# A change to a kernel

A Trainium2 kernel in Tile. Each change is traced through the code before it is run; then its result is given, and at the end why.

## The inputs

From the reference program:

~~~python
D_MODEL = 1024
BATCH = 1
SEQ = 256
DEPTH = 2
D_FF = 2816
EPS = 1e-6
Q_BLOCK = 128
NEG_INF = -1e30
MLA_HEADS = 8
MLA_NOPE_DIM = 64
MLA_ROPE_DIM = 32
MLA_V_DIM = 64
MLA_Q_RANK = 256
MLA_KV_RANK = 128
ROPE_BASE = 10000.0
DIFF_HEADS = 8
DIFF_HEAD_DIM = 32
POOL_WINDOWS = (2, 4, 8, 16)
POOL_GROUP = 128
POOL_WIDTH = POOL_GROUP * len(POOL_WINDOWS)
N_BRANCH = 3
BRANCH_WIDTH = 512
DIFF_QK = DIFF_HEADS * 2 * DIFF_HEAD_DIM
DIFF_V = DIFF_HEADS * 2 * DIFF_HEAD_DIM
GATE_WIDTH = N_BRANCH * D_MODEL
IN_SPLITS = (MLA_Q_RANK, MLA_KV_RANK, MLA_ROPE_DIM, DIFF_QK, DIFF_QK, DIFF_V, POOL_WIDTH, GATE_WIDTH)
IN_WIDTH = sum(IN_SPLITS)
kernel_name = "hybrid_mla_diffattn_pool_macaron"
~~~

The reference program's inputs, by name, type and shape:

~~~text
x: float32 [1, 256, 1024]
positions: int32 [1, 256]
ffn1_norm: float32 [2, 1024]
ffn1_w_gate: float32 [2, 1024, 2816]
ffn1_w_up: float32 [2, 1024, 2816]
ffn1_w_down: float32 [2, 2816, 1024]
mix_norm: float32 [2, 1024]
w_in: float32 [2, 1024, 5536]
mla_q_norm: float32 [2, 256]
mla_w_uq: float32 [2, 256, 768]
mla_kv_norm: float32 [2, 128]
mla_w_ukv: float32 [2, 128, 1024]
diff_lambda_q1: float32 [2, 32]
diff_lambda_k1: float32 [2, 32]
diff_lambda_q2: float32 [2, 32]
diff_lambda_k2: float32 [2, 32]
diff_subln: float32 [2, 64]
pool_w: float32 [2, 4, 128, 128]
pool_b: float32 [2, 4, 128]
pool_scale: float32 [2, 512]
w_branch: float32 [2, 3, 512, 1024]
w_out: float32 [2, 1024, 1024]
ffn2_norm: float32 [2, 1024]
ffn2_w_gate: float32 [2, 1024, 2816]
ffn2_w_up: float32 [2, 1024, 2816]
ffn2_w_down: float32 [2, 2816, 1024]
final_norm: float32 [1024]
~~~

## The kernel

This version passes the check below.

~~~python
import math
from contextlib import ExitStack
import numpy as np
import concourse.bass as bass
import concourse.tile as tile
from concourse import mybir
from concourse.masks import make_identity
from concourse._compat import with_exitstack
F32 = mybir.dt.float32
F32R = mybir.dt.float32r
I32 = mybir.dt.int32
AF = mybir.ActivationFunctionType
ALU = mybir.AluOpType
AX = mybir.AxisListType
P = 128
D = 1024
S = 256
DEPTH = 2
DFF = 2816
EPS = 1e-6
KD = D // P
KF = DFF // P
NH = 8
ROPE_HALF = 16
MLA_SCALE = 96.0 ** -0.5
DIFF_SCALE = 32.0 ** -0.5
NEG = -1e30
C_CQ, C_DQ, C_DK, C_DV, C_P, C_G = 0, 416, 928, 1440, 1952, 2464
SM_F1, SM_MX, SM_F2, SM_QN, SM_KVN, SM_SUB, SM_PB, SM_PS, SM_N = 0, 8, 16, 24, 26, 27, 28, 32, 36
SM_INV = SM_N * DEPTH
SM_RC = SM_INV + ROPE_HALF
SM_DS = SM_RC + 64
SM_SL = SM_DS + 4
SM_W = SM_SL + NH
def ffn_chunks():
    c = 0
    while c < DFF:
        n = min(512, DFF - c)
        yield c, n
        c += n
def plan():
    tiles = []
    def add(name, layer, k, nk, c, nc_):
        tiles.append((name, layer, k, nk, c, nc_))
    def ffn(layer, pre):
        for c, n in ffn_chunks():
            step = 4 if n == 512 else 8
            for w in ("gate", "up"):
                for k in range(0, KD, step):
                    add(f"{pre}_w_{w}", layer, k, step, c, n)
        for half in range(2):
            for k in range(0, KF, 4):
                add(f"{pre}_w_down", layer, k, min(4, KF - k), half * 512, 512)
    for l in range(DEPTH):
        ffn(l, "ffn1")
        for c, n in ((C_CQ, 416), (C_P, 512), (C_DQ, 512)):
            for k in (0, 4):
                add("w_in", l, k, 4, c, n)
        add("mla_w_uq", l, 0, 2, 0, 768)
        add("ukv", l, 0, 1, 0, 1024)
        for c in (C_DK, C_DV):
            for k in (0, 4):
                add("w_in", l, k, 4, c, 512)
        add("pool", l, 0, 4, 0, 128)
        for half in range(2):
            for i in range(3):
                for k in (0, 4):
                    add("w_in", l, k, 4, C_G + i * D + half * 512, 512)
        for half in range(2):
            for i in (2, 0, 1):
                add(f"w_branch{i}", l, 0, 4, half * 512, 512)
        for half in range(2):
            for k in (0, 4):
                add("w_out", l, k, 4, half * 512, 512)
        ffn(l, "ffn2")
    return tiles
@with_exitstack
def trunk(ctx, tc, x, positions, wall, small, lamrow, fnorm, out):
    nc = tc.nc
    offs, off = {}, 0
    for t in plan():
        offs[t] = off
        off += P * t[3] * t[5]
    const = ctx.enter_context(tc.tile_pool(name="const", bufs=1))
    wp = ctx.enter_context(tc.tile_pool(name="wp", bufs=3))
    s8 = ctx.enter_context(tc.tile_pool(name="s8", bufs=1))
    tp = ctx.enter_context(tc.tile_pool(name="tp", bufs=2))
    sp = ctx.enter_context(tc.tile_pool(name="sp", bufs=4))
    pa = ctx.enter_context(tc.tile_pool(name="pa", bufs=4, space=bass.MemoryType.PSUM))
    pt = ctx.enter_context(tc.tile_pool(name="pt", bufs=3, space=bass.MemoryType.PSUM))
    po = ctx.enter_context(tc.tile_pool(name="po", bufs=1, space=bass.MemoryType.PSUM))
    def acc():
        return pa.tile([P, 512], F32, tag="acc", name="acc")
    def trp():
        return pt.tile([P, 512], F32, tag="tr", name="tr")
    def big(shape, dt, name):
        return s8.tile(shape, dt, tag="s8", name=name, bufs=7)
    def big2(shape, dt, name):
        return s8.tile(shape, dt, tag="y", name=name, bufs=3)
    h = const.tile([P, 2, D], F32, name="h")
    ident = const.tile([P, P], F32, name="ident")
    sm = const.tile([P, SM_W], F32, name="sm")
    mhalf = const.tile([P, 16], F32, name="mhalf")
    def load_x(n):
        for t in range(2):
            nc.sync.dma_start(out=h[:, t, n * 512:(n + 1) * 512], in_=x[t * P:(t + 1) * P, n * 512:(n + 1) * 512])
    load_x(0)
    nc.scalar.dma_start(out=sm, in_=small)
    make_identity(nc, ident)
    nc.vector.memset(mhalf, -0.5)
    def col(l, at, n=1):
        return sm[:, l * SM_N + at:l * SM_N + at + n]
    def wsrc(spec):
        _, _, _, nk, _, n = spec
        return wall[offs[spec]:offs[spec] + P * nk * n].rearrange("(p k n) -> p k n", p=P, k=nk)
    def wraw(spec):
        raw = wp.tile([P, spec[3], spec[5]], F32, tag="raw", name="raw")
        nc.sync.dma_start(out=raw, in_=wsrc(spec))
        return raw
    def wsplit(spec):
        _, _, _, nk, _, n = spec
        raw = wp.tile([P, nk, n], F32, tag="raw", name="raw")
        hi = wp.tile([P, nk, n], F32R, tag="hi", name="hi")
        lo = wp.tile([P, nk, n], F32R, tag="lo", name="lo")
        first = offs[spec] < 2 * P * 2048
        step = 1 if first else nk
        for k in range(0, nk, step):
            ks = slice(k, k + step)
            nc.sync.dma_start(out=raw[:, ks], in_=wsrc(spec)[:, ks])
            if offs[spec] == 0 and k == 1:
                load_x(1)
        fl = lambda a: a.rearrange("p k n -> p (k n)")
        rawf, hif, lof = fl(raw), fl(hi), fl(lo)
        step = n if first else nk * n // 2
        for k in range(0, nk * n, step):
            ks = slice(k, k + step)
            nc.scalar.copy(out=hif[:, ks], in_=rawf[:, ks])
            nc.vector.tensor_tensor(out=lof[:, ks], in0=rawf[:, ks], in1=hif[:, ks].bitcast(F32), op=ALU.subtract)
        return hi, lo
    def mm3(ps, lh, ll, rh, rl, start, stop):
        nc.tensor.matmul(ps, lhsT=lh, rhs=rh, start=start, stop=False)
        nc.tensor.matmul(ps, lhsT=lh, rhs=rl, start=False, stop=False)
        nc.tensor.matmul(ps, lhsT=ll, rhs=rh, start=False, stop=stop)
    def gemm_tokens(specs, xh, xl, n, before=None):
        ps = [acc(), acc()]
        last = specs[-1][2] + specs[-1][3] - 1
        for i, spec in enumerate(specs):
            wh, wl = wsplit(spec)
            if before and i == len(specs) - 1:
                before()
            order = [(j, t) for j in range(spec[3]) for t in range(2)]
            if i == len(specs) - 1:
                order.sort(key=lambda jt: jt[1])
            for j, t in order:
                k = spec[2] + j
                if True:
                    tk = slice(t * P, (t + 1) * P)
                    mm3(ps[t][:, :n], xh(k)[:, tk], xl(k)[:, tk], wh[:, j, :], wl[:, j, :], k == 0, k == last)
        return ps
    def rsqrt_mean(dst, src, n):
        nc.vector.tensor_scalar(out=dst, in0=src, scalar1=1.0 / n, scalar2=EPS, op0=ALU.mult, op1=ALU.add)
        nc.gpsimd.tensor_tensor(out=dst, in0=dst, in1=mhalf[:, :dst.shape[1]], op=ALU.pow)
    class Norm:
        def __init__(self, l, at):
            self.l, self.at, self.second = l, at, False
            self.hi = big([P, KD, S], F32R, "uhi")
            self.lo = big([P, KD, S], F32R, "ulo")
            self.ss = sp.tile([P, 2, 2], F32, tag="ss", name="ss", bufs=2)
        def half(self, n, squares=True):
            for j in range(2):
                ps = trp()
                for i in range(2):
                    k = n * 4 + j * 2 + i
                    for t in range(2):
                        nc.tensor.transpose(
                            out=ps[:, (i * 2 + t) * P:(i * 2 + t + 1) * P],
                            in_=h[:, t, k * P:(k + 1) * P], identity=ident)
                for i in range(2):
                    k = n * 4 + j * 2 + i
                    g = col(self.l, self.at + k)
                    src = ps[:, i * S:(i + 1) * S]
                    nc.scalar.activation(out=self.hi[:, k, :], in_=src, func=AF.Identity, scale=g)
                    nc.vector.scalar_tensor_tensor(
                        out=self.lo[:, k, :], in0=src, scalar=g, in1=self.hi[:, k, :].bitcast(F32),
                        op0=ALU.mult, op1=ALU.subtract)
            if squares:
                self.squares(n)
        def squares(self, n):
            if self.second:
                for t in range(2):
                    sq = tp.tile([P, 512], F32, tag="C", name="sq")
                    hs = h[:, t, n * 512:(n + 1) * 512]
                    nc.gpsimd.tensor_tensor(out=sq, in0=hs, in1=hs, op=ALU.mult)
                    nc.vector.tensor_reduce(out=self.ss[:, n, t:t + 1], in_=sq, axis=AX.X, op=ALU.add)
                return
            for t in range(2):
                sq = tp.tile([P, 512], F32, tag="C", name="sq")
                nc.scalar.activation(out=sq, in_=h[:, t, n * 512:(n + 1) * 512], func=AF.Square,
                                     accum_out=self.ss[:, n, t:t + 1])
        def factor(self):
            self.r = sp.tile([P, 2], F32, tag="r", name="r", bufs=2)
            nc.vector.tensor_tensor(out=self.r, in0=self.ss[:, 0, :], in1=self.ss[:, 1, :], op=ALU.add)
            rsqrt_mean(self.r, self.r, D)
        def xh(self, k):
            return self.hi[:, k, :]
        def xl(self, k):
            return self.lo[:, k, :]
    def split_evac(hi, lo, src, scale=None):
        if scale is None:
            nc.scalar.copy(out=hi, in_=src)
            nc.vector.tensor_tensor(out=lo, in0=src, in1=hi.bitcast(F32), op=ALU.subtract)
        else:
            nc.scalar.activation(out=hi, in_=src, func=AF.Identity, scale=scale)
            nc.vector.scalar_tensor_tensor(out=lo, in0=src, scalar=scale, in1=hi.bitcast(F32),
                                           op0=ALU.mult, op1=ALU.subtract)
    def ffn(l, pre, u, following, midway=None):
        ghi = [big([P, 8, S], F32R, "ghi") for _ in range(3)]
        glo = [big2([P, 8, S], F32R, "glo") for _ in range(3)]
        for c, n in ffn_chunks():
            if c == 1024 and midway:
                midway(u.r)
            step = 4 if n == 512 else 8
            ks = range(0, KD, step)
            pg = gemm_tokens([(f"{pre}_w_gate", l, k, step, c, n) for k in ks], u.xh, u.xl, n,
                             (lambda: u.half(1, False)) if u.second else None)
            if c == 0:
                if u.second:
                    u.squares(0)
                    u.squares(1)
                    u.second = False
                u.factor()
            sg = [tp.tile([P, 512], F32, tag="B", name="sg") for _ in range(2)]
            for t in range(2):
                nc.scalar.activation(out=sg[t][:, :n], in_=pg[t][:, :n], func=AF.Silu, scale=u.r[:, t:t + 1])
            pu = gemm_tokens([(f"{pre}_w_up", l, k, step, c, n) for k in ks], u.xh, u.xl, n)
            g = [tp.tile([P, 512], F32, tag="A", name="g", bufs=4) for _ in range(2)]
            for t in range(2):
                nc.vector.scalar_tensor_tensor(out=g[t][:, :n], in0=pu[t][:, :n], scalar=u.r[:, t:t + 1],
                                               in1=sg[t][:, :n], op0=ALU.mult, op1=ALU.mult)
            for j in range(0, n // P, 2):
                ps = trp()
                for i in range(2):
                    for t in range(2):
                        nc.tensor.transpose(out=ps[:, (i * 2 + t) * P:(i * 2 + t + 1) * P],
                                            in_=g[t][:, (j + i) * P:(j + i + 1) * P], identity=ident)
                k = c // P + j
                split_evac(ghi[k // 8][:, k % 8:k % 8 + 2, :].rearrange("p k s -> p (k s)"),
                           glo[k // 8][:, k % 8:k % 8 + 2, :].rearrange("p k s -> p (k s)"), ps)
        nxt = following() if following else None
        for half in range(2):
            pd = gemm_tokens([(f"{pre}_w_down", l, k, min(4, KF - k), half * 512, 512) for k in range(0, KF, 4)],
                             lambda k: ghi[k // 8][:, k % 8, :], lambda k: glo[k // 8][:, k % 8, :], 512)
            for t in range(2):
                hs = h[:, t, half * 512:(half + 1) * 512]
                nc.vector.scalar_tensor_tensor(out=hs, in0=pd[t], scalar=0.5, in1=hs, op0=ALU.mult, op1=ALU.add)
            if nxt:
                nxt.half(half)
            elif l == DEPTH - 1 and pre == "ffn2":
                last_half(half)
        return nxt
    cosk = const.tile([P, 2, ROPE_HALF], F32, name="cosk")
    sink = const.tile([P, 2, ROPE_HALF], F32, name="sink")
    cosq = const.tile([P, 2, ROPE_HALF], F32, name="cosq")
    sinq = const.tile([P, 2, ROPE_HALF], F32, name="sinq")
    mask = const.tile([P, S], F32, name="mask")
    ndist = const.tile([P, 2, S], F32, name="ndist")
    neglam = const.tile([P, DEPTH], F32, name="neglam")
    subc = const.tile([P, DEPTH], F32, name="subc")
    groups = [(0, range(p, NH, 2), P) for p in range(2)]
    groups += [(1, range(p + 4 * j, p + 4 * j + 4, 2), S) for j in range(2) for p in range(2)]
    def tables(after):
        pi = sp.tile([P, 2], I32, tag="pi", name="pi", bufs=1)
        pr = tp.tile([P, S], I32, tag="C", name="pr")
        nc.gpsimd.tensor_copy(out=pi, in_=after)
        nc.gpsimd.tensor_copy(out=pr[:, :2], in_=after)
        nc.scalar.dma_start(out=pi, in_=positions.rearrange("b (t p) -> (b p) t", p=P))
        nc.scalar.dma_start(out=pr, in_=positions.broadcast_to([P, S]))
        part = big([P, 2, 2, S], F32, "part")
        ci = sp.tile([P, 2, 2], I32, tag="ci", name="ci", bufs=1)
        cf = sp.tile([P, 2, 2], F32, tag="cf", name="cf", bufs=1)
        ri = tp.tile([P, 2, S], I32, tag="C", name="ri")
        rf = tp.tile([P, 2, S], F32, tag="B", name="rf")
        for src, di, df in ((pi, ci, cf), (pr, ri, rf)):
            nc.vector.tensor_scalar(out=di[:, 0, :], in0=src, scalar1=12, scalar2=None, op0=ALU.arith_shift_right)
            nc.vector.tensor_scalar(out=di[:, 1, :], in0=src, scalar1=4095, scalar2=None, op0=ALU.bitwise_and)
            nc.vector.tensor_copy(out=df, in_=di)
        for t in range(2):
            nc.vector.tensor_scalar(out=part[:, t, 0, :], in0=rf[:, 0, :], scalar1=cf[:, 0, t:t + 1], scalar2=4096.0,
                                    op0=ALU.subtract, op1=ALU.mult)
            nc.vector.tensor_scalar(out=part[:, t, 1, :], in0=rf[:, 1, :], scalar1=cf[:, 1, t:t + 1], scalar2=None,
                                    op0=ALU.subtract)
            nc.vector.tensor_tensor(out=part[:, t, 0, :], in0=part[:, t, 0, :], in1=part[:, t, 1, :], op=ALU.add)
            nc.vector.scalar_tensor_tensor(out=ndist[:, t, :], in0=part[:, t, 0, :], scalar=-1.0, in1=part[:, t, 0, :],
                                           op0=ALU.mult, op1=ALU.min)
            nc.gpsimd.affine_select(out=ndist[:, t, :], in_=ndist[:, t, :], compare_op=ALU.is_ge, fill=-1e33,
                                    base=t * P, pattern=[[-1, S]], channel_multiplier=1)
        nc.gpsimd.memset(mask, 0.0)
        nc.gpsimd.affine_select(out=mask, in_=mask, compare_op=ALU.is_ge, fill=NEG,
                                base=P, pattern=[[-1, S]], channel_multiplier=1)
        pf = sp.tile([P, 2], F32, tag="pf", name="pf", bufs=1)
        nc.vector.tensor_copy(out=pf, in_=pi)
        ang = sp.tile([P, 2, ROPE_HALF], F32, tag="ang", name="ang", bufs=1)
        kk = sp.tile([P, 2, ROPE_HALF], F32, tag="kk", name="kk", bufs=1)
        for t in range(2):
            nc.vector.tensor_scalar(out=ang[:, t, :], in0=sm[:, SM_INV:SM_INV + ROPE_HALF], scalar1=pf[:, t:t + 1],
                                    scalar2=None, op0=ALU.mult)
        nc.vector.tensor_scalar(out=kk, in0=ang, scalar1=1.0 / (2.0 * math.pi), scalar2=12582912.0,
                                op0=ALU.mult, op1=ALU.add)
        nc.vector.tensor_scalar(out=kk, in0=kk, scalar1=-12582912.0, scalar2=None, op0=ALU.add)
        rest = 2.0 * math.pi
        for bits in (5, 13, 21, 40):
            c = math.floor(rest * 2.0 ** bits) / 2.0 ** bits if bits < 40 else rest
            rest -= c
            nc.vector.scalar_tensor_tensor(out=ang, in0=kk, scalar=-c, in1=ang, op0=ALU.mult, op1=ALU.add)
        lim = 3.1415925
        nc.vector.tensor_scalar(out=ang, in0=ang, scalar1=lim, scalar2=-lim, op0=ALU.min, op1=ALU.max)
        nc.scalar.activation(out=sink, in_=ang, func=AF.Sin)
        nc.scalar.activation(out=kk, in_=ang, func=AF.Abs)
        nc.vector.tensor_scalar(out=kk, in0=kk, scalar1=-1.0, scalar2=math.pi / 2, op0=ALU.mult, op1=ALU.add)
        nc.scalar.activation(out=cosk, in_=kk, func=AF.Sin)
        nc.vector.tensor_scalar(out=sinq, in0=sink, scalar1=MLA_SCALE, scalar2=None, op0=ALU.mult)
        nc.vector.tensor_scalar(out=cosq, in0=cosk, scalar1=MLA_SCALE, scalar2=None, op0=ALU.mult)
        lr = tp.tile([P, DEPTH, 4, 32], F32, tag="C", name="lr")
        nc.scalar.dma_start(out=lr.rearrange("p l f d -> p (l f d)"), in_=lamrow.broadcast_to([P, DEPTH * P]))
        lpr = tp.tile([P, DEPTH, 2, 32], F32, tag="C", name="lpr")
        nc.vector.tensor_tensor(out=lpr, in0=lr[:, :, 0::2, :], in1=lr[:, :, 1::2, :], op=ALU.mult)
        le = sp.tile([P, DEPTH, 2], F32, tag="le", name="le", bufs=1)
        nc.vector.tensor_reduce(out=le, in_=lpr, axis=AX.X, op=ALU.add)
        nc.scalar.activation(out=le, in_=le, func=AF.Exp)
        for l in range(DEPTH):
            li = 0.8 - 0.6 * math.exp(-0.3 * l)
            nc.vector.tensor_tensor(out=neglam[:, l:l + 1], in0=le[:, l, 1:2], in1=le[:, l, 0:1], op=ALU.subtract)
            nc.vector.tensor_scalar(out=neglam[:, l:l + 1], in0=neglam[:, l:l + 1], scalar1=-li, scalar2=None, op0=ALU.add)
            nc.vector.tensor_scalar(out=subc[:, l:l + 1], in0=col(l, SM_SUB), scalar1=1.0 - li, scalar2=None, op0=ALU.mult)
    def rope(eng, dst1, dst2, x1, x2, cos, sin, shape, out_shape=None):
        tmp = [sp.tile(shape, F32, tag="rt", name="rt", bufs=4) for _ in range(4)]
        eng.tensor_tensor(out=tmp[0], in0=x1, in1=cos, op=ALU.mult)
        eng.tensor_tensor(out=tmp[1], in0=x2, in1=sin, op=ALU.mult)
        eng.tensor_tensor(out=tmp[2], in0=x2, in1=cos, op=ALU.mult)
        eng.tensor_tensor(out=tmp[3], in0=x1, in1=sin, op=ALU.mult)
        b = [t.broadcast_to(out_shape) if out_shape else t for t in tmp]
        eng.tensor_tensor(out=dst1, in0=b[0], in1=b[1], op=ALU.subtract)
        eng.tensor_tensor(out=dst2, in0=b[2], in1=b[3], op=ALU.add)
    def mixing(l, u, following):
        wi = lambda c, n: [("w_in", l, k, 4, c, n) for k in (0, 4)]
        ps = gemm_tokens(wi(C_CQ, 416), u.xh, u.xl, 416)
        u.factor()
        dg = tp.tile([P, 2, P], F32, tag="C", name="dg")
        for t in range(2):
            nc.vector.tensor_scalar(out=dg[:, t, :], in0=ident, scalar1=u.r[:, t:t + 1], scalar2=None, op0=ALU.mult)
        prb = trp()
        nc.tensor.matmul(prb[:, :S], lhsT=ones, rhs=dg.rearrange("p t q -> p (t q)"), start=True, stop=True)
        rb = tp.tile([P, S], F32, tag="rb", name="rb", bufs=1)
        nc.vector.tensor_copy(out=rb, in_=prb[:, :S])
        sq2 = sp.tile([P, 2, 2], F32, tag="sq2", name="sq2", bufs=2)
        r2 = sp.tile([P, 2], F32, tag="r2", name="r2", bufs=2)
        nc.vector.tensor_tensor(out=r2, in0=u.r, in1=u.r, op=ALU.mult)
        for t in range(2):
            for i, (a, b) in enumerate(((0, 256), (256, 384))):
                sq = tp.tile([P, 512], F32, tag="C", name="sq")
                nc.scalar.activation(out=sq[:, :b - a], in_=ps[t][:, a:b], func=AF.Square,
                                     accum_out=sq2[:, t, i:i + 1])
            nc.vector.tensor_scalar(out=sq2[:, t, :], in0=sq2[:, t, :], scalar1=r2[:, t:t + 1], scalar2=None, op0=ALU.mult)
        nc.vector.tensor_scalar(out=sq2[:, :, 0], in0=sq2[:, :, 0], scalar1=1.0 / 256, scalar2=EPS, op0=ALU.mult, op1=ALU.add)
        nc.vector.tensor_scalar(out=sq2[:, :, 1], in0=sq2[:, :, 1], scalar1=1.0 / 128, scalar2=EPS, op0=ALU.mult, op1=ALU.add)
        sq2f = sq2.rearrange("p t i -> p (t i)")
        nc.gpsimd.tensor_tensor(out=sq2f, in0=sq2f, in1=mhalf[:, :4], op=ALU.pow)
        cs = []
        for t in range(2):
            nc.vector.tensor_scalar(out=sq2[:, t, :], in0=sq2[:, t, :], scalar1=u.r[:, t:t + 1], scalar2=None, op0=ALU.mult)
            c = tp.tile([P, 512], F32, tag="B", name="c")
            nc.vector.tensor_scalar(out=c[:, :256], in0=ps[t][:, :256], scalar1=sq2[:, t, 0:1], scalar2=None, op0=ALU.mult)
            nc.vector.tensor_scalar(out=c[:, 256:384], in0=ps[t][:, 256:384], scalar1=sq2[:, t, 1:2], scalar2=None, op0=ALU.mult)
            kr = sp.tile([P, 32], F32, tag="kr", name="kr", bufs=2)
            nc.vector.tensor_scalar(out=kr, in0=ps[t][:, 384:416], scalar1=u.r[:, t:t + 1], scalar2=None, op0=ALU.mult)
            krr = c[:, 384:512].rearrange("p (r d) -> p r d", r=4)
            rope(nc.gpsimd, krr[:, :, :16], krr[:, :, 16:], kr[:, :16], kr[:, 16:], cosk[:, t, :], sink[:, t, :], [P, 1, 16], [P, 4, 16])
            cs.append(c)
        cTh = tp.tile([P, 3, S], F32R, tag="cTh", name="cTh", bufs=1)
        cTl = tp.tile([P, 3, S], F32R, tag="cTl", name="cTl", bufs=1)
        q8 = big([P, 8, S], F32, "q8")
        k8 = big([P, 8, S], F32, "k8")
        qT, kT = q8[:96], k8[:96]
        d8 = big([P, 2, 4, S], F32, "d8")
        v8 = big([P, 2, 2, 512], F32, "v8")
        pp = big([P, 2, 4, S], F32, "pp")
        dqT, dkT = d8[:, 0], d8[:, 1]
        pT = pp[:, 0]
        def gemm_dims(c, evac):
            w = [wsplit(spec) for spec in wi(c, 512)]
            for j in range(2):
                ps = acc()
                for i in range(2):
                    m = j * 2 + i
                    for k in range(KD):
                        wh, wl = w[k // 4]
                        mm3(ps[:, i * S:(i + 1) * S], wh[:, k % 4, m * P:(m + 1) * P], wl[:, k % 4, m * P:(m + 1) * P],
                            u.xh(k), u.xl(k), k == 0, k == KD - 1)
                evac(j, ps.rearrange("p (i s) -> p i s", i=2))
        rbb = rb.rearrange("p (o s) -> p o s", o=1).broadcast_to([P, 2, S])
        def scaled(dst, const_):
            def evac(j, ps):
                for i in range(2):
                    nc.vector.scalar_tensor_tensor(out=dst[:, j * 2 + i, :], in0=ps[:, i, :], scalar=const_(j * 2 + i), in1=rb,
                                                   op0=ALU.mult, op1=ALU.mult)
            return evac
        yT = {}
        gemm_dims(C_P, scaled(pT, lambda j: 1.0))
        for j in range(2):
            ptr = trp()
            for i in range(2):
                for t in range(2):
                    nc.tensor.transpose(out=ptr[:, (i * 2 + t) * P:(i * 2 + t + 1) * P],
                                        in_=cs[t][:, (j * 2 + i) * P:(j * 2 + i + 1) * P], identity=ident)
            for i in range(2):
                src = ptr[:, i * S:(i + 1) * S]
                if j * 2 + i < 3:
                    split_evac(cTh[:, j * 2 + i, :], cTl[:, j * 2 + i, :], src, col(l, SM_QN + j * 2 + i))
                else:
                    for e, copy in enumerate((nc.scalar.copy, nc.vector.tensor_copy)):
                        copy(out=k8[64:96, 4 * e:4 * e + 4, :],
                             in_=src[64:96].rearrange("p (o s) -> p o s", o=1).broadcast_to([32, 4, S]))
        gemm_dims(C_DQ, scaled(dqT, lambda j: sm[:, SM_DS + j:SM_DS + j + 1]))
        qns = []
        uqh, uql = wsplit(("mla_w_uq", l, 0, 2, 0, 768))
        for t in range(2):
            cb = cosq[:, t:t + 1, :].broadcast_to([P, 4, 16])
            sb = sinq[:, t:t + 1, :].broadcast_to([P, 4, 16])
            for j in range(2):
                ps = acc()
                for k in range(2):
                    tk, cs_ = slice(t * P, (t + 1) * P), slice(j * 384, (j + 1) * 384)
                    mm3(ps[:, :384], cTh[:, k, tk], cTl[:, k, tk], uqh[:, k, cs_], uql[:, k, cs_], k == 0, k == 1)
                psv = ps[:, :384].rearrange("p (h d) -> p h d", d=96)
                qn = tp.tile([P, 4, 96], F32, tag="qn", name="qn", bufs=4)
                qns.append((t, j, qn))
                qr = sp.tile([P, 4, 32], F32, tag="qr", name="qr", bufs=2)
                nc.scalar.mul(out=qn[:, :, :64], in_=psv[:, :, :64], mul=MLA_SCALE)
                nc.vector.tensor_copy(out=qr, in_=psv[:, :, 64:])
                rope(nc.vector, qn[:, :, 64:80], qn[:, :, 80:], qr[:, :, :16], qr[:, :, 16:], cb, sb, [P, 4, 16])
        kvh, kvl = wsplit(("ukv", l, 0, 1, 0, 1024))
        for j in range(4):
            ps = acc()
            for i in range(2):
                m = j * 2 + i
                cs_ = slice(m * 64, (m + 1) * 64)
                mm3(ps[:64, i * S:(i + 1) * S], kvh[:, 0, cs_], kvl[:, 0, cs_], cTh[:, 2, :], cTl[:, 2, :], True, True)
            nc.vector.tensor_copy(out=kT[:64, 2 * j:2 * j + 2, :].rearrange("p i s -> p (i s)"), in_=ps[:64])
        for t in range(2):
            ps = acc()
            tk = slice(t * P, (t + 1) * P)
            mm3(ps, cTh[:, 2, tk], cTl[:, 2, tk], kvh[:, 0, 512:], kvl[:, 0, 512:], True, True)
            nc.scalar.copy(out=v8[:, 0, t, :], in_=ps)
        for t, j, qn in qns:
            ptr = trp()
            for i in range(4):
                nc.tensor.transpose(out=ptr[:96, i * P:(i + 1) * P], in_=qn[:, i, :], identity=ident)
            nc.vector.tensor_copy(out=qT[:, 4 * j:4 * j + 4, t * P:(t + 1) * P],
                                  in_=ptr[:96].rearrange("p (i q) -> p i q", i=4))
        def scores_mla(g):
            qt, hds, nk = groups[g]
            ps = trp()
            for i, hd in enumerate(hds):
                nc.tensor.matmul(ps[:, i * nk:(i + 1) * nk], lhsT=qT[:, hd, qt * P:(qt + 1) * P], rhs=kT[:, hd, :nk],
                                 start=True, stop=True)
            return ps
        def scores_diff(g, m):
            qt, hds, nk = groups[g]
            ps = trp()
            for i, hd in enumerate(hds):
                a = ((hd % 2) * 2 + m) * 32
                nc.tensor.matmul(ps[:, i * nk:(i + 1) * nk], lhsT=dqT[a:a + 32, hd // 2, qt * P:(qt + 1) * P],
                                 rhs=dkT[a:a + 32, hd // 2, :nk], start=True, stop=True)
            return ps
        def softmax(g, ps, bias, sums, slope):
            qt, hds, nk = groups[g]
            nh = len(hds)
            e = tp.tile([P, 512], F32, tag="A", name="e", bufs=4)
            mx = sp.tile([P, 4], F32, tag="mx", name="mx")
            for i in range(nh):
                sl = slice(i * nk, (i + 1) * nk)
                nc.vector.tensor_tensor_reduce(out=e[:, sl], in0=ps[:, sl], in1=bias, scale=-1.0, scalar=3e38,
                                               op0=ALU.add, op1=ALU.min, accum_out=mx[:, i:i + 1])
            if slope:
                nc.vector.tensor_tensor(out=mx[:, :nh], in0=mx[:, :nh], in1=sm[:, SM_SL + hds[0]:SM_SL + hds[-1] + 1:2],
                                        op=ALU.mult)
            for i, hd in enumerate(hds):
                sl = slice(i * nk, (i + 1) * nk)
                nc.scalar.activation(out=e[:, sl], in_=e[:, sl], func=AF.Exp, bias=mx[:, i:i + 1],
                                     scale=-(2.0 ** -(hd + 1)) if slope else -1.0, accum_out=sums[:, i:i + 1])
            return e
        def attend(g, e, v, o):
            qt, hds, nk = groups[g]
            ptr = trp()
            for j in range(4):
                nc.tensor.transpose(out=ptr[:, j * P:(j + 1) * P], in_=e[:, j * P:(j + 1) * P], identity=ident)
            eT = tp.tile([P, 512], F32, tag="C", name="eT")
            nc.vector.tensor_copy(out=eT, in_=ptr)
            nkt = nk // P
            for i, hd in enumerate(hds):
                for kt in range(nkt):
                    j = i * nkt + kt
                    nc.tensor.matmul(o[:, hd * 64:(hd + 1) * 64], lhsT=eT[:, j * P:(j + 1) * P],
                                     rhs=v[:, kt, hd * 64:(hd + 1) * 64], start=(kt == 0), stop=(kt == nkt - 1))
        def heads(ap):
            return ap.rearrange("p (h d) -> p h d", h=NH)
        def over64(ap):
            return ap.rearrange("p (h o) -> p h o", o=1).broadcast_to([P, NH, 64])
        def finish(branch, qt, o1, scale):
            y = yT[branch]
            ptr = trp()
            for j in range(4):
                nc.tensor.transpose(out=ptr[:, j * P:(j + 1) * P], in_=o1[:, j * P:(j + 1) * P], identity=ident)
            split_evac(y[:, 0, :, qt * P:(qt + 1) * P], y[:, 1, :, qt * P:(qt + 1) * P],
                       ptr.rearrange("p (j q) -> p j q", j=4), scale)
        def normalised(o, sums):
            rs = sp.tile([P, NH], F32, tag="rs", name="rs")
            nc.vector.reciprocal(out=rs, in_=sums)
            o1 = tp.tile([P, 512], F32, tag="B", name="o1")
            nc.vector.tensor_tensor(out=heads(o1), in0=heads(o), in1=over64(rs), op=ALU.mult)
            return o1
        yT[0] = big2([P, 2, 4, S], F32R, "y0")
        late = []
        for qt in range(2):
            o = po.tile([P, 512], F32, tag="o", name="o")
            sums = sp.tile([P, NH], F32, tag="sum", name="sums")
            for g in range(6):
                if groups[g][0] != qt:
                    continue
                _, hds, nk = groups[g]
                hs = slice(hds[0], hds[-1] + 1, 2)
                e = softmax(g, scores_mla(g), mask[:, S - nk:], sums[:, hs], False)
                attend(g, e, v8[:, 0], o)
            late.append((0, qt, normalised(o, sums), None))
            if qt == 1:
                finish(*late.pop(0))
        gemm_dims(C_DK, scaled(dkT, lambda j: 1.0))
        ps = gemm_tokens(wi(C_DV, 512), u.xh, u.xl, 512)
        for t in range(2):
            nc.scalar.activation(out=v8[:, 1, t, :], in_=ps[t], func=AF.Identity, scale=u.r[:, t:t + 1])
        finish(*late.pop(0))
        eng = nc.gpsimd
        for g in range(4):
            src = pT[:, g, :]
            for lev in range(g + 1):
                w = 1 << lev
                dst = pp[:, 1, (g % 2) * 2 + lev % 2, :]
                eng.tensor_tensor(out=dst[:, w:], in0=src[:, w:], in1=src[:, :S - w], op=ALU.add)
                eng.tensor_copy(out=dst[:, :w], in_=src[:, :w])
                src = dst
            w = 2 << g
            rc = sm[:, SM_RC + g * 16:SM_RC + (g + 1) * 16]
            eng.tensor_tensor(out=src[:, :16], in0=src[:, :16], in1=rc, op=ALU.mult)
            eng.tensor_tensor(out=pT[:, g, :16], in0=src[:, :16], in1=pT[:, g, :16], op=ALU.subtract)
            nc.vector.scalar_tensor_tensor(out=pT[:, g, 16:], in0=src[:, 16:], scalar=1.0 / w, in1=pT[:, g, 16:],
                                           op0=ALU.mult, op1=ALU.subtract)
        pw = wraw(("pool", l, 0, 4, 0, 128))
        yT[2] = big2([P, 2, 4, S], F32R, "y2")
        for j in range(2):
            ps = acc()
            for i in range(2):
                g = 2 * j + i
                nc.tensor.matmul(ps[:, i * S:(i + 1) * S], lhsT=pw[:, g, :], rhs=pT[:, g, :], start=True, stop=True)
            y = tp.tile([P, 2, S], F32, tag="C", name="yp")
            for i in range(2):
                g = 2 * j + i
                nc.vector.tensor_scalar(out=y[:, i, :], in0=ps[:, i * S:(i + 1) * S], scalar1=col(l, SM_PB + g),
                                        scalar2=col(l, SM_PS + g), op0=ALU.add, op1=ALU.mult)
            split_evac(yT[2][:, 0, 2 * j:2 * j + 2, :], yT[2][:, 1, 2 * j:2 * j + 2, :], y)
        yT[1] = big2([P, 2, 4, S], F32R, "y1")
        for qt in range(2):
            o = po.tile([P, 512], F32, tag="o", name="o")
            s0 = sp.tile([P, NH], F32, tag="sum", name="s0")
            s1 = sp.tile([P, NH], F32, tag="sum1", name="s1", bufs=2)
            for g in range(6):
                if groups[g][0] != qt:
                    continue
                _, hds, nk = groups[g]
                nh, sl2 = len(hds), slice(hds[0], hds[-1] + 1, 2)
                bs = ndist[:, qt, :nk]
                e0 = softmax(g, scores_diff(g, 0), bs, s0[:, sl2], True)
                e1 = softmax(g, scores_diff(g, 1), bs, s1[:, sl2], True)
                cf = sp.tile([P, 4], F32, tag="cfd", name="cfd")
                nc.vector.reciprocal(out=cf[:, :nh], in_=s1[:, sl2])
                nc.vector.scalar_tensor_tensor(out=cf[:, :nh], in0=s0[:, sl2], scalar=neglam[:, l:l + 1],
                                               in1=cf[:, :nh], op0=ALU.mult, op1=ALU.mult)
                for i in range(nh):
                    sl = slice(i * nk, (i + 1) * nk)
                    nc.vector.scalar_tensor_tensor(out=e0[:, sl], in0=e1[:, sl], scalar=cf[:, i:i + 1], in1=e0[:, sl],
                                                   op0=ALU.mult, op1=ALU.add)
                attend(g, e0, v8[:, 1], o)
            o1 = normalised(o, s0)
            sq = tp.tile([P, 512], F32, tag="C", name="sq")
            nc.gpsimd.tensor_tensor(out=sq, in0=o1, in1=o1, op=ALU.mult)
            hs = sp.tile([P, NH], F32, tag="hs", name="hs")
            nc.vector.tensor_reduce(out=hs, in_=heads(sq), axis=AX.X, op=ALU.add)
            rsqrt_mean(hs, hs, 64)
            nc.gpsimd.tensor_tensor(out=heads(o1), in0=heads(o1), in1=over64(hs), op=ALU.mult)
            late.append((1, qt, o1, subc[:, l:l + 1]))
            if qt == 1:
                finish(*late.pop(0))
        rh = sp.tile([P, 2], F32, tag="rh", name="rh", bufs=2)
        nc.vector.tensor_scalar(out=rh, in0=u.r, scalar1=0.5, scalar2=None, op0=ALU.mult)
        gate = [big([P, 2, D], F32, "gate") for _ in range(3)]
        for half in range(2):
            for i in range(3):
                ps = gemm_tokens(wi(C_G + i * D + half * 512, 512), u.xh, u.xl, 512)
                for t in range(2):
                    nc.scalar.activation(out=gate[i][:, t, half * 512:(half + 1) * 512], in_=ps[t], func=AF.Tanh,
                                         scale=rh[:, t:t + 1])
        def merged(half):
            for j in range(2):
                ptr = trp()
                for i in range(2):
                    for t in range(2):
                        nc.tensor.transpose(out=ptr[:, (i * 2 + t) * P:(i * 2 + t + 1) * P],
                                            in_=m[:, half, t, (2 * j + i) * P:(2 * j + i + 1) * P], identity=ident)
                split_evac(mT[half][:, 0, 2 * j:2 * j + 2, :].rearrange("p k s -> p (k s)"),
                           mT[half][:, 1, 2 * j:2 * j + 2, :].rearrange("p k s -> p (k s)"), ptr, 0.5)
        m = big([P, 2, 2, 512], F32, "m")
        mT = big([P, 2, 4, S], F32R, "mT0"), big([P, 2, 4, S], F32R, "mT1")
        for half in range(2):
            for n, i in enumerate((2, 0, 1)):
                while n == 2 and late:
                    finish(*late.pop(0))
                ps = gemm_tokens([(f"w_branch{i}", l, 0, 4, half * 512, 512)],
                                 lambda k: yT[i][:, 0, k, :], lambda k: yT[i][:, 1, k, :], 512)
                if half and n == 0:
                    merged(0)
                for t in range(2):
                    mh = m[:, half, t, :]
                    gt = gate[i][:, t, half * 512:(half + 1) * 512]
                    if n == 0:
                        nc.vector.scalar_tensor_tensor(out=mh, in0=gt, scalar=1.0, in1=ps[t], op0=ALU.add, op1=ALU.mult)
                    else:
                        tmp = tp.tile([P, 512], F32, tag="C", name="tmp")
                        nc.vector.scalar_tensor_tensor(out=tmp, in0=gt, scalar=1.0, in1=ps[t], op0=ALU.add, op1=ALU.mult)
                        nc.vector.tensor_tensor(out=mh, in0=mh, in1=tmp, op=ALU.add)
        nxt = following()
        for half in range(2):
            ps = gemm_tokens([("w_out", l, k, 4, half * 512, 512) for k in (0, 4)],
                             lambda k: mT[k // 4][:, 0, k % 4, :], lambda k: mT[k // 4][:, 1, k % 4, :], 512,
                             (lambda: merged(1)) if half == 0 else None)
            for t in range(2):
                hs = h[:, t, half * 512:(half + 1) * 512]
                nc.vector.tensor_tensor(out=hs, in0=ps[t], in1=hs, op=ALU.add)
            nxt.half(half)
        return nxt
    ones = const.tile([P, P], F32, name="ones")
    nc.vector.memset(ones, 1.0)
    hf = {}
    def last_half(n):
        if n == 0:
            hf["fn"] = big([P, D], F32, "fn")
            nc.scalar.dma_start(out=hf["fn"], in_=fnorm.broadcast_to([P, D]))
            hf["ss"] = sp.tile([P, 2, 2], F32, tag="ss", name="ss", bufs=2)
            hf["o"] = big([P, 2, D], F32, "of")
            hf["r"] = sp.tile([P, 2], F32, tag="r", name="r", bufs=2)
        ss, o = hf["ss"], hf["o"]
        ns = slice(n * 512, (n + 1) * 512)
        for t in range(2):
            sq = tp.tile([P, 512], F32, tag="C", name="sq")
            nc.scalar.activation(out=sq, in_=h[:, t, ns], func=AF.Square, accum_out=ss[:, n, t:t + 1])
        r = hf["r"]
        if n == 0:
            nc.vector.tensor_scalar(out=r, in0=ss[:, 0, :], scalar1=1.0 / D, scalar2=EPS, op0=ALU.mult, op1=ALU.add)
        else:
            nc.vector.scalar_tensor_tensor(out=r, in0=ss[:, 1, :], scalar=1.0 / D, in1=r, op0=ALU.mult, op1=ALU.add)
            nc.gpsimd.tensor_tensor(out=r, in0=r, in1=mhalf[:, :2], op=ALU.pow)
        for t in range(2):
            nc.vector.tensor_tensor(out=o[:, t, ns], in0=h[:, t, ns], in1=hf["fn"][:, ns], op=ALU.mult)
        if n == 1:
            for t in range(2):
                rt = r[:, t:t + 1]
                nc.vector.tensor_scalar(out=o[:, t, :512], in0=o[:, t, :512], scalar1=rt, scalar2=None, op0=ALU.mult)
                nc.scalar.activation(out=o[:, t, 512:], in_=o[:, t, 512:], func=AF.Identity, scale=rt)
                (nc.sync, nc.scalar)[t].dma_start(out=out[t * P:(t + 1) * P, :], in_=o[:, t, :])
    u = Norm(0, SM_F1)
    u.half(0, False)
    u.second = True
    for l in range(DEPTH):
        u = ffn(l, "ffn1", u, lambda: Norm(l, SM_MX), tables if l == 0 else None)
        u = mixing(l, u, lambda: Norm(l, SM_F2))
        u = ffn(l, "ffn2", u, (lambda: Norm(l + 1, SM_F1)) if l + 1 < DEPTH else None)
def packed_weights(inputs):
    arrays = {k: inputs[k] for k in ("ffn1_w_gate", "ffn1_w_up", "ffn1_w_down", "w_in", "mla_w_uq", "w_out",
                                     "ffn2_w_gate", "ffn2_w_up", "ffn2_w_down")}
    ukv = inputs["mla_w_ukv"].reshape(DEPTH, P, NH, 2, 64)
    arrays["ukv"] = ukv.transpose(0, 1, 3, 2, 4).reshape(DEPTH, P, 1024)
    arrays["pool"] = inputs["pool_w"].reshape(DEPTH, 4 * P, P)
    for i in range(3):
        arrays[f"w_branch{i}"] = inputs["w_branch"][:, i]
    parts = []
    for name, l, k, nk, c, n in plan():
        block = arrays[name][l, k * P:(k + nk) * P, c:c + n]
        parts.append(block.reshape(nk, P, n).transpose(1, 0, 2).reshape(-1))
    return np.concatenate(parts)
def packed_small(inputs):
    small = np.zeros((P, SM_W), np.float32)
    for l in range(DEPTH):
        b = l * SM_N
        for at, name in ((SM_F1, "ffn1_norm"), (SM_MX, "mix_norm"), (SM_F2, "ffn2_norm"), (SM_QN, "mla_q_norm"),
                         (SM_KVN, "mla_kv_norm"), (SM_PB, "pool_b"), (SM_PS, "pool_scale")):
            v = inputs[name][l].reshape(-1, P)
            small[:, b + at:b + at + v.shape[0]] = v.T
        small[:64, b + SM_SUB] = inputs["diff_subln"][l]
        small[64:, b + SM_SUB] = inputs["diff_subln"][l]
    small[:, SM_INV:SM_INV + ROPE_HALF] = np.float32(10000.0) ** (-np.arange(ROPE_HALF, dtype=np.float32) / ROPE_HALF)
    for j in range(4):
        small[:64, SM_DS + j] = np.float32(DIFF_SCALE) * np.float32(2.0) ** (2 * j + 1)
        small[64:, SM_DS + j] = np.float32(DIFF_SCALE) * np.float32(2.0) ** (2 * j + 2)
    small[:, SM_SL:SM_SL + NH] = np.float32(2.0) ** -np.arange(1, NH + 1)
    for g in range(4):
        small[:, SM_RC + g * 16:SM_RC + (g + 1) * 16] = np.float32(1) / np.minimum(np.arange(16) + 1, 2 << g).astype(np.float32)
    return small
def kernel(**inputs):
    import concourse.bacc as bacc
    from concourse.bass_utils import run_bass_kernel_spmd
    inputs = {k: np.asarray(v) for k, v in inputs.items()}
    arrays = {
        "x": np.ascontiguousarray(inputs["x"].reshape(S, D)),
        "positions": np.ascontiguousarray(inputs["positions"].reshape(1, S)),
        "wall": packed_weights(inputs),
        "small": packed_small(inputs),
        "lamrow": np.concatenate([inputs[f"diff_lambda_{n}"][l] for l in range(DEPTH) for n in ("q1", "k1", "q2", "k2")]).reshape(1, -1),
        "fnorm": np.ascontiguousarray(inputs["final_norm"].reshape(1, D)),
    }
    nc = bacc.Bacc("TRN2", target_bir_lowering=False, num_devices=1)
    aps = [nc.dram_tensor(k, a.shape, mybir.dt.from_np(a.dtype), kind="ExternalInput").ap() for k, a in arrays.items()]
    out = nc.dram_tensor("out", (S, D), F32, kind="ExternalOutput").ap()
    with tile.TileContext(nc) as tc:
        trunk(tc, *aps, out)
    r = run_bass_kernel_spmd(nc, [arrays], core_ids=[0])
    return r.results[0]["out"].reshape(1, S, D)
~~~

## The check

Each version is built for the chip and then run in the instruction-level simulator with its race detector on. The run must end, and the outputs must be finite and agree with the reference within bounds. A version can fail by a data race, a semaphore race, a deadlock, NaN or inf, wrong values, a read of memory that it has not written, or a refusal by the build. The simulator fills memory that was never written with NaN and refuses most reads of bytes that still belong to an earlier tile. Tile gives a tile its slot at its first write; tiles of one tag take their slots in the order in which the code first writes them, while other ready work may be reordered; a deadlock over slots is found when the kernel is built.

## Change 1, to the kernel above

~~~diff
--- before.py
+++ after.py
@@ -75,7 +75,7 @@
         ffn(l, "ffn2")
     return tiles
 @with_exitstack
-def trunk(ctx, tc, x, positions, wall, small, lamrow, fnorm, out):
+def trunk(ctx, tc, x, xt, positions, wall, small, lamrow, fnorm, out):
     nc = tc.nc
     offs, off = {}, 0
     for t in plan():
@@ -101,11 +101,8 @@
     ident = const.tile([P, P], F32, name="ident")
     sm = const.tile([P, SM_W], F32, name="sm")
     mhalf = const.tile([P, 16], F32, name="mhalf")
-    def load_x(n):
-        for t in range(2):
-            nc.sync.dma_start(out=h[:, t, n * 512:(n + 1) * 512], in_=x[t * P:(t + 1) * P, n * 512:(n + 1) * 512])
-    load_x(0)
     nc.scalar.dma_start(out=sm, in_=small)
+    xT = s8.tile([P, KD, S], F32, tag="s8", name="xT", bufs=7)
     make_identity(nc, ident)
     nc.vector.memset(mhalf, -0.5)
     def col(l, at, n=1):
@@ -127,8 +124,8 @@
         for k in range(0, nk, step):
             ks = slice(k, k + step)
             nc.sync.dma_start(out=raw[:, ks], in_=wsrc(spec)[:, ks])
-            if offs[spec] == 0 and k == 1:
-                load_x(1)
+            if offs[spec] == 0 and k < 3:
+                u.first(2 * k + 2)
         fl = lambda a: a.rearrange("p k n -> p (k n)")
         rawf, hif, lof = fl(raw), fl(hi), fl(lo)
         step = n if first else nk * n // 2
@@ -162,11 +159,11 @@
         nc.gpsimd.tensor_tensor(out=dst, in0=dst, in1=mhalf[:, :dst.shape[1]], op=ALU.pow)
     class Norm:
         def __init__(self, l, at):
-            self.l, self.at, self.second = l, at, False
+            self.l, self.at = l, at
             self.hi = big([P, KD, S], F32R, "uhi")
             self.lo = big([P, KD, S], F32R, "ulo")
             self.ss = sp.tile([P, 2, 2], F32, tag="ss", name="ss", bufs=2)
-        def half(self, n, squares=True):
+        def half(self, n):
             for j in range(2):
                 ps = trp()
                 for i in range(2):
@@ -183,16 +180,15 @@
                     nc.vector.scalar_tensor_tensor(
                         out=self.lo[:, k, :], in0=src, scalar=g, in1=self.hi[:, k, :].bitcast(F32),
                         op0=ALU.mult, op1=ALU.subtract)
-            if squares:
-                self.squares(n)
+            self.squares(n)
+        def first(self, k0):
+            nc.sync.dma_start(out=xT[:, k0:k0 + 2], in_=xt[k0 * P:(k0 + 2) * P].rearrange("(k p) s -> p k s", p=P))
+            for k in range(k0, k0 + 2):
+                g = col(self.l, self.at + k)
+                nc.vector.tensor_scalar(out=self.hi[:, k, :], in0=xT[:, k, :], scalar1=g, scalar2=None, op0=ALU.mult)
+                nc.vector.scalar_tensor_tensor(out=self.lo[:, k, :], in0=xT[:, k, :], scalar=g,
+                                               in1=self.hi[:, k, :].bitcast(F32), op0=ALU.mult, op1=ALU.subtract)
         def squares(self, n):
-            if self.second:
-                for t in range(2):
-                    sq = tp.tile([P, 512], F32, tag="C", name="sq")
-                    hs = h[:, t, n * 512:(n + 1) * 512]
-                    nc.gpsimd.tensor_tensor(out=sq, in0=hs, in1=hs, op=ALU.mult)
-                    nc.vector.tensor_reduce(out=self.ss[:, n, t:t + 1], in_=sq, axis=AX.X, op=ALU.add)
-                return
             for t in range(2):
                 sq = tp.tile([P, 512], F32, tag="C", name="sq")
                 nc.scalar.activation(out=sq, in_=h[:, t, n * 512:(n + 1) * 512], func=AF.Square,
@@ -221,13 +217,14 @@
                 midway(u.r)
             step = 4 if n == 512 else 8
             ks = range(0, KD, step)
-            pg = gemm_tokens([(f"{pre}_w_gate", l, k, step, c, n) for k in ks], u.xh, u.xl, n,
-                             (lambda: u.half(1, False)) if u.second else None)
+            pg = gemm_tokens([(f"{pre}_w_gate", l, k, step, c, n) for k in ks], u.xh, u.xl, n)
             if c == 0:
-                if u.second:
-                    u.squares(0)
-                    u.squares(1)
-                    u.second = False
+                if l == 0 and pre == "ffn1":
+                    for n_ in range(2):
+                        for t in range(2):
+                            cs_ = slice(n_ * 512, (n_ + 1) * 512)
+                            nc.sync.dma_start(out=h[:, t, cs_], in_=x[t * P:(t + 1) * P, cs_])
+                        u.squares(n_)
                 u.factor()
             sg = [tp.tile([P, 512], F32, tag="B", name="sg") for _ in range(2)]
             for t in range(2):
@@ -676,8 +673,7 @@
                 nc.scalar.activation(out=o[:, t, 512:], in_=o[:, t, 512:], func=AF.Identity, scale=rt)
                 (nc.sync, nc.scalar)[t].dma_start(out=out[t * P:(t + 1) * P, :], in_=o[:, t, :])
     u = Norm(0, SM_F1)
-    u.half(0, False)
-    u.second = True
+    u.first(0)
     for l in range(DEPTH):
         u = ffn(l, "ffn1", u, lambda: Norm(l, SM_MX), tables if l == 0 else None)
         u = mixing(l, u, lambda: Norm(l, SM_F2))
@@ -719,6 +715,7 @@
     inputs = {k: np.asarray(v) for k, v in inputs.items()}
     arrays = {
         "x": np.ascontiguousarray(inputs["x"].reshape(S, D)),
+        "xt": np.ascontiguousarray(inputs["x"].reshape(S, D).T),
         "positions": np.ascontiguousarray(inputs["positions"].reshape(1, S)),
         "wall": packed_weights(inputs),
         "small": packed_small(inputs),
~~~

### Trace

1. Hunks in order.
 - The `trunk` signature gains `xt` after `x`.
 - `load_x` and `load_x(0)` go. `xT` appears, `[P, KD, S]` F32, in pool `s8`, tag `s8`, bufs 7.
 - `wsplit` calls `u.first(2 * k + 2)` for k<3 at offset 0, in place of `load_x(1)`.
 - `Norm` loses `second` and the `squares` flag, and `half` always calls `squares`.
 - `Norm.first` is new: one sync DMA into `xT`, then VectorE writes of `hi` and `lo`.
 - `squares` loses its GpSimd branch.
 - `ffn` drops its `before` argument. It loads `h` at c==0 for layer 0 ffn1, then calls `squares`.
 - The start-up becomes `u.first(0)`.
 - The host `arrays` dict gains `xt` second.

2. Arguments. The dict order is x, xt, positions, wall, small, lamrow, fnorm, and `trunk(tc, *aps, out)` passes them by position. The signature reads `x, xt, positions, wall, small, lamrow, fnorm, out`, so all eight match. `xt` is x.T made contiguous, with shape (1024, 256).

3. Name resolution. `wsplit` reads `u` but never assigns it, so this is the `u` of `trunk`. Is it bound in time? `u = Norm(0, SM_F1)` and `u.first(0)` run before the loop. `u = ffn(...)` rebinds only on return. During the first weight load, `u` is therefore the first Norm. Only one spec has offset 0: `("ffn1_w_gate", 0, 0, 4, 0, 512)`. `xT` and `col` are both defined before the first call. No remaining line names `second`, `load_x` or `half(…, False)`.

4. Coverage of `hi`, `lo` and `xT`. `first` is true for offset 0, so step is 1 and k takes 0, 1, 2, 3. The start covers k-tiles 0 and 1. Trip k=0 calls `first(2)` for 2 and 3, trip k=1 calls `first(4)` for 4 and 5, and trip k=2 calls `first(6)` for 6 and 7. Trip k=3 is skipped. All eight are covered. The second spec has offset P*2048 and adds none. The first matmul is traced after this `wsplit` returns, so every reader of `u.xh(k)` follows its writer in program order.

5. Layout. The source `xt[k0*P:(k0+2)*P].rearrange("(k p) s -> p k s", p=P)` is [128, 2, 256], and the destination `xT[:, k0:k0 + 2]` is [128, 2, 256]. Element (p, k, s) is x[s, k*128+p]. The old path transposed `h[:, t, k*P:(k+1)*P]` into columns (i*2+t)*128, so its column s=t*128+q held x[s, k*128+p]. The values are equal. On the SBUF side the partitions come from dim 0 alone, as the Trainium skill's SBUF page requires. The gain column `self.at + k` keeps the packing `v.reshape(-1, P).T`.

6. VectorE operands in `first`. `tensor_scalar` takes an F32 SBUF source and a [P, 1] scalar, and its output is F32R. Is rounding into F32R on this engine a new thing? `lo` is already written by VectorE as F32R, so the output type is in use there. `hi` used to come from ScalarE. `lo` is computed as x*g − `hi.bitcast(F32)`, read back from whatever was stored, so hi+lo stays x*g up to lo's rounding, even if the engines differ in a last bit. Both inputs of the second instruction start at partition 0, so no quadrant mismatch arises. The same-engine read of `hi` right after its write needs a semaphore, since the Trainium skill's VectorE page says the drain does not protect it. Both accesses are on a pool tile, so Tile emits the wait.

7. Gain data. `sm` arrives by `nc.scalar.dma_start(out=sm, in_=small)`, traced before any `first`. The VectorE reads are ordered after it by the tracked write.

8. Slots of tag `s8`. `xT` is 8*256*4 = 8192 bytes, the same as `uhi`. With bufs=7 equal to that of `big`, the space does not grow. The first writes go xT, uhi, ulo, then ghi0 (c=0), then part and ghi1 (c=1024), then ghi2 (c=2048). Even if xT were never freed this would be 7 tiles. Its last reader is the `lo` write for k=7, inside the first weight load, so it is free before ghi0 needs anything. The next Norm's two tiles are first written after down-projection half 0. By then xT and part have finished readers, and the old uhi and ulo end with the last up gemm. That leaves three ghi plus two new tiles in seven slots.

9. Sync queue. The order is xT(0,1), raw k0, xT(2,3), raw k1, xT(4,5), raw k2, xT(6,7), raw k3. The raw tile already has its slot and xT has its own. None of these DMAs waits on PE work, so no cycle forms. Within xT, the later DMAs write k ranges disjoint from those VectorE is reading.

10. `h` now arrives late. Who reads it before the loads? The old readers were the transposes in `u.half` and the squares. Both early `half` calls are gone. The loads at c==0 cover n_ 0 and 1 with t 0 and 1, which is all four quarters. `u.squares(n_)` follows its two loads and reads `h[:, t, n*512:(n+1)*512]`, exactly the bytes written. The later residual additions and `nxt.half` come after. Tile tracks all these reads.

11. Statistics. `squares` fills `ss[:, 0, 0:2]` and `ss[:, 1, 0:2]` through `accum_out`, four columns in all. `factor` then adds `ss[:, 0, :]` and `ss[:, 1, :]`. Nothing is left unwritten. Tag `C` with two slots sees four `sq` tiles, each read by no later instruction, so it rotates freely. The loop uses `n_`, so the chunk width `n` for `sg` is intact, and reuse of `t` is harmless. ScalarE may idle until `h` arrives, with the gate sums held in two of the four `acc` banks. The `h` DMAs depend on no PSUM slot, and the sync DMAs ahead of them are the `xT` loads and weight loads for gemms that do not need `h`. This is a delay only.

12. Removed blocks. The early PE transposes and their `tr` banks vanish, so waits on those banks vanish with them. `ident` and `mhalf` are still made before their readers. Later Norms call `half(half)`, whose default already ran the ScalarE squares. Mixing's `before` lambda still matches `gemm_tokens`.

13. Weighing. No fault was found. The riskiest new access is the VectorE write of `hi` as F32R from the incrementally loaded `xT`. It is closed by the `lo` line, which subtracts the stored `hi`, and by the k<3 calls that fill all eight blocks before the first matmul. Some doubt remains over F32R handling of a `tensor_scalar` output. The forecast is that the version passes.

Verdict before the run: it passes the check (chance of passing: 91 in 100).

### Result

The version passed the check.

## Why change 1 passed

A near version read memory that it had not written, or went out of bounds:

~~~text
RuntimeError: Attempt to read data for sbuf tensor xT_84 (id: 10) accessed memory that's uninitialized
~~~

From that version to this one:

~~~diff
--- before.py
+++ after.py
@@ -104,7 +104,4 @@
     nc.scalar.dma_start(out=sm, in_=small)
     xT = s8.tile([P, KD, S], F32, tag="s8", name="xT", bufs=7)
-    def load_xT(k):
-        nc.sync.dma_start(out=xT[:, k:k + 2], in_=xt[k * P:(k + 2) * P].rearrange("(k p) s -> p k s", p=P))
-    load_xT(0)
     make_identity(nc, ident)
     nc.vector.memset(mhalf, -0.5)
@@ -129,5 +126,5 @@
             nc.sync.dma_start(out=raw[:, ks], in_=wsrc(spec)[:, ks])
             if offs[spec] == 0 and k < 3:
-                load_xT(2 * k + 2)
+                u.first(2 * k + 2)
         fl = lambda a: a.rearrange("p k n -> p (k n)")
         rawf, hif, lof = fl(raw), fl(hi), fl(lo)
@@ -185,6 +182,7 @@
                         op0=ALU.mult, op1=ALU.subtract)
             self.squares(n)
-        def first(self):
-            for k in range(KD):
+        def first(self, k0):
+            nc.sync.dma_start(out=xT[:, k0:k0 + 2], in_=xt[k0 * P:(k0 + 2) * P].rearrange("(k p) s -> p k s", p=P))
+            for k in range(k0, k0 + 2):
                 g = col(self.l, self.at + k)
                 nc.vector.tensor_scalar(out=self.hi[:, k, :], in0=xT[:, k, :], scalar1=g, scalar2=None, op0=ALU.mult)
@@ -676,5 +674,5 @@
                 (nc.sync, nc.scalar)[t].dma_start(out=out[t * P:(t + 1) * P, :], in_=o[:, t, :])
     u = Norm(0, SM_F1)
-    u.first()
+    u.first(0)
     for l in range(DEPTH):
         u = ffn(l, "ffn1", u, lambda: Norm(l, SM_MX), tables if l == 0 else None)
~~~

The place to break was the order between filling `xT` and reading it. `first(k0)` issues the DMA into `xT[:, k0:k0 + 2]`, and the next lines read exactly those two k-blocks, so each read follows its write in program order and Tile supplies the wait. `u.first(0)` covers blocks 0 and 1. `if offs[spec] == 0 and k < 3:` with `u.first(2 * k + 2)` covers 2 to 7. All eight are split before `wsplit` returns, hence before the first matmul is traced.

In the near version only `load_xT(0)` stood ahead of `u.first()`, whose `for k in range(KD)` read all eight blocks. The loads of blocks 2 to 7 came later, from `load_xT(2 * k + 2)` inside the first `wsplit`. Tile orders a read after writes already traced, so the read of block 2 had no write to wait for. The message names `xT_84` as uninitialized; that block 2 was the first met is likely, since the message gives no index. The deciding rule comes from the code's trace order together with the message.

The late load of `h` is sound by the same test: both halves are loaded before their own `u.squares(n_)`, and no earlier reader remains once the early `half` calls are gone.

The trace in hindsight. Step 4 decided it, together with step 9's order: each pair of blocks is loaded, then read. Step 13 misstates the cover: "the k<3 calls that fill all eight blocks" is false, since three calls fill six and `u.first(0)` fills the other two, as step 4 had it. Step 1's "`ffn` drops its `before` argument" is false too: the argument dropped is the one `ffn` passed to `gemm_tokens`, which keeps its parameter. The slot count of seven in step 8 and the eight arguments in step 2 recount correctly. Step 13's doubt about an F32R `tensor_scalar` output is settled for the build and the simulator; a chip was not run.

To carry over. When a tile's load is cut into pieces issued from inside another helper, list for each piece the traced write and the first traced read, because Tile can only order a read after a write already traced.
